# A change to a kernel

A Trainium2 kernel in Tile. Each change is traced through the code before it is run; then its result is given, and at the end why.

## The reference

~~~python
import numpy as np
def setup_inputs():
    batch, seq_len, hidden_dim = 8, 1024, 1024
    intermediate_dim = 4 * hidden_dim
    return {
        "x": np.random.randn(batch, seq_len, hidden_dim).astype(np.float32),
        "w1": np.random.randn(hidden_dim, intermediate_dim).astype(np.float32),
        "w2": np.random.randn(intermediate_dim, hidden_dim).astype(np.float32),
    }
def reference(x: np.ndarray, w1: np.ndarray, w2: np.ndarray) -> np.ndarray:
    h = x @ w1
    h = 0.5 * h * (1 + np.tanh(np.sqrt(2 / np.pi) * (h + 0.044715 * h ** 3)))
    return (h @ w2).astype(np.float32)
import numpy as _np_drawn
_drawn = setup_inputs
def setup_inputs():
    _np_drawn.random.seed(129880786)
    return _drawn()
~~~

## The kernel

This version passes the check below.

~~~python
from contextlib import ExitStack
import concourse.bass as bass
import concourse.tile as tile
from concourse import bass_utils, mybir
from concourse.masks import make_identity
from concourse._compat import with_exitstack
F32 = mybir.dt.float32
DT = mybir.dt.float16
GT = mybir.dt.float16
GELU = mybir.ActivationFunctionType.Gelu_apprx_tanh
ADD = mybir.AluOpType.add
SUB = mybir.AluOpType.subtract
P = 128
B_TERMS = {
    1: ("11", SUB, "22"),
    2: ("11", None, None),
    3: ("12", ADD, "22"),
    4: ("21", ADD, "11"),
    5: ("22", None, None),
    6: ("11", ADD, "12"),
    7: ("21", ADD, "22"),
}
A_TERMS = {
    1: ("11", "22"),
    2: ("21", "22"),
    3: ("11", None),
    4: ("22", None),
    5: ("12", "11"),
    6: ("21", "11"),
    7: ("12", "22"),
}
SUMS = (4, 1, 3, 7, 6)
PLAIN = (2, 5)
BLOCKS = ("21", "11", "22", "12")
INNER = (6, 7)
ORDER = (4, 5, 1, 2, 3, 7, 6)
@with_exitstack
def kernel_body(
    ctx: ExitStack,
    tc: tile.TileContext,
    x: bass.AP,
    w1: bass.AP,
    w2: bass.AP,
    out: bass.AP,
):
    nc = tc.nc
    x2 = x.flatten_outer_dims()
    out2 = out.flatten_outer_dims()
    T, H = x2.shape
    _, I = w1.shape
    _, O = w2.shape
    SB = 1024
    HT = SB // 2
    NSB = T // SB
    KH = H // P // 2
    NI = I // P // 2
    OH = O // 2
    NQ = HT // P
    QC = 4
    QW = QC * P
    up = ctx.enter_context(tc.tile_pool(name="up", bufs=26))
    gp = ctx.enter_context(tc.tile_pool(name="gp", bufs=1))
    gcp = ctx.enter_context(tc.tile_pool(name="gcp", bufs=4))
    tp = ctx.enter_context(tc.tile_pool(name="tp", bufs=10))
    consts = ctx.enter_context(tc.tile_pool(name="consts", bufs=1))
    dram = ctx.enter_context(tc.tile_pool(name="dram", bufs=1, space=bass.MemoryType.DRAM))
    xdram = ctx.enter_context(tc.tile_pool(name="xdram", bufs=2, space=bass.MemoryType.DRAM))
    pp = ctx.enter_context(tc.tile_pool(name="pp", bufs=8, space=bass.MemoryType.PSUM))
    w1v = w1.rearrange("(k p) (b i) -> b p k i", p=P, b=2)
    w2v = w2.rearrange("(a c p) (b o) -> b a p c o", a=2, p=P, b=2)
    w1_d = [dram.tile([P, 7, KH * QW], DT, name=f"w1_d{q}") for q in range(NI // QC)]
    raw_d = [dram.tile([P, 4, KH * QW], DT, name=f"raw_d{q}") for q in range(NI // QC)]
    in_d = {m: dram.tile([P, 7, NI // 2, OH // 2], DT, name=f"in_d{m}") for m in INNER}
    w2_d = [dram.tile([P, 7, QC * OH], DT, name=f"w2_d{q}") for q in range(NI // QC)]
    raw2_d = [dram.tile([P, 4, QC * OH], DT, name=f"raw2_d{q}") for q in range(NI // QC)]
    def psum():
        return pp.tile([P, HT], F32, name="ps")
    def temp():
        return tp.tile([P, HT], F32, name="tmp")
    def unit(rows, cols):
        return up.tile([P, rows, cols], DT, name="u")
    def tt(out, in0, in1, op):
        nc.vector.tensor_tensor(out=out, in0=in0, in1=in1, op=op)
    def flat(t):
        return t.rearrange("p a b -> p (a b)")
    def load_in_order(out, in_, **kw):
        return tc.keep_in_program_order(nc.sync.dma_start(out=out, in_=in_, **kw))
    def pool_copy(out, in_):
        pool_last[0] = nc.gpsimd.tensor_copy(out=out, in_=in_)
    pool_last = [None]
    def make_sum(ops, m, raw, rows, cols, sl=slice(None)):
        u, op, v = B_TERMS[m]
        if op is None:
            ops[m] = raw[u]
            return
        if m not in ops:
            ops[m] = unit(rows, cols)
        tt(ops[m][:, :, sl], raw[u][:, :, sl], raw[v][:, :, sl], op)
    def cast_in(dst, src, cast, staged=False):
        if staged:
            st = up.tile([P] + list(dst.shape[1:]), F32, name="u")
        else:
            st = gcp.tile([P] + list(dst.shape[1:]), F32, name="gc")
        load_in_order(st, src)
        cast(out=dst, in_=st)
    def raw_units(rows, cols, bs=(1, 2)):
        return {f"{a}{b}": unit(rows, cols) for b in bs for a in (2, 1)}
    class MadeQuad:
        def __init__(self, q, first):
            self.q, self.first, self.ops = q, first, {}
            self.raw = raw_units(KH, QW)
            for m in PLAIN:
                self.ops[m] = self.raw[B_TERMS[m][0]]
            if not first:
                for b, t in self.raw.items():
                    nc.sync.dma_start(out=flat(t), in_=raw_d[q][:, BLOCKS.index(b), :])
        def load(self):
            for b, t in self.raw.items():
                k0 = (int(b[0]) - 1) * KH
                for k in range(0, KH, 2):
                    cast_in(
                        t[:, k:k + 2, :],
                        w1v[int(b[1]) - 1, :, k0 + k:k0 + k + 2, self.q * QW:(self.q + 1) * QW],
                        nc.scalar.copy if k else pool_copy,
                    )
        def load_cols(self, c, n):
            cs = slice(c * P, (c + n) * P)
            kn = 2 * KH // n
            for b in range(2):
                cast = (nc.scalar.copy, pool_copy)[b]
                for k in range(2 * KH - kn, -1, -kn):
                    st = gcp.tile([P, kn, n * P], F32, name="gc")
                    load_in_order(st, w1v[b, :, k:k + kn, cs])
                    for a in range(k // KH, (k + kn) // KH):
                        cast(
                            out=self.raw[f"{a + 1}{b + 1}"][:, :, cs],
                            in_=st[:, a * KH - k:(a + 1) * KH - k, :],
                        )
            return cs
        def sum(self, m, sl=slice(None)):
            make_sum(self.ops, m, self.raw, KH, QW, sl)
            if not self.first:
                nc.gpsimd.dma_start(out=w1_d[self.q][:, m - 1, :], in_=flat(self.ops[m]))
        def keep_raw(self):
            for b, t in self.raw.items():
                load_in_order(raw_d[self.q][:, BLOCKS.index(b), :], flat(t))
    def load_ops(d, raw, ms, rows, cols):
        ops = {}
        for m in ms:
            t = unit(rows, cols)
            src = raw[:, BLOCKS.index(B_TERMS[m][0]), :] if m in PLAIN else d[:, m - 1, :]
            nc.sync.dma_start(out=flat(t), in_=src)
            ops[m] = t
        return ops
    class XOps(dict):
        def __init__(self, blocks):
            self.blocks = blocks
            self[3], self[4] = blocks["11"], blocks["22"]
        def make(self, *ms):
            for m in ms:
                u, v = A_TERMS[m]
                self[m] = unit(KH, HT)
                tt(self[m], self.blocks[u], self.blocks[v], SUB)
    def x_blocks():
        return {b: unit(KH, HT) for b in ("22", "21", "12", "11")}
    def x_first():
        identity = consts.tile([P, P], F32, name="identity")
        make_identity(nc, identity)
        blocks = x_blocks()
        xs = XOps(blocks)
        for a in (1, 0):
            for q in range(NQ):
                r0 = a * HT + q * P
                xn = up.tile([P, 2, HT], F32, name="u")
                load_in_order(flat(xn), x2[r0:r0 + P, :])
                for k in (1, 0):
                    ps = psum()
                    for j in range(KH):
                        nc.tensor.matmul(
                            ps[:, j * P:(j + 1) * P],
                            lhsT=xn[:, k, j * P:(j + 1) * P],
                            rhs=identity,
                            is_transpose=True,
                            start=(j == 0),
                            stop=(j == KH - 1),
                        )
                    eng = nc.vector.tensor_copy if k == 0 else nc.scalar.copy
                    eng(
                        out=blocks[f"{a + 1}{k + 1}"][:, :, q * P:(q + 1) * P],
                        in_=ps.rearrange("p (j t) -> p j t", t=P),
                    )
            if a:
                xs.make(2)
        return xs
    def x_cast(s, after):
        xb = xdram.tile([SB, H], DT, name="xb")
        with tc.issue_after(after.ins):
            for q in range(0, SB, P):
                nc.gpsimd.dma_start(out=xb[q:q + P, :], in_=x2[s * SB + q:s * SB + q + P, :])
        return xb
    def x_transpose(xb, dma):
        blocks = x_blocks()
        for b, t in blocks.items():
            a, k = int(b[0]) - 1, int(b[1]) - 1
            for j in range(KH):
                dma(
                    t[:, j, :],
                    xb[a * HT:(a + 1) * HT, (k * KH + j) * P:(k * KH + j + 1) * P],
                    transpose=True,
                )
        return blocks
    def matmul1(xs, sb):
        g = {b: gp.tile([P, NI, HT], GT, name=f"g{b}") for b in ("11", "12", "21", "22")}
        def product(bank, w, m, first, last):
            ops, cs = w
            for k in range(KH):
                nc.tensor.matmul(
                    bank,
                    lhsT=ops[m][:, k, cs],
                    rhs=xs[m][:, k, :],
                    start=(first and k == 0),
                    stop=(k == KH - 1),
                    skip_group_check=not first,
                )
        def gelu(b, c, src):
            nc.scalar.activation(out=g[b][:, c, :], in_=src, func=GELU)
        late = None
        def finish(c, w, q, s2):
            product(q, w, 6, False, True)
            c22 = temp()
            tt(c22, q, s2, ADD)
            gelu("22", c, c22)
        quads = []
        def ahead(q, step):
            if q == NI // QC:
                return
            if sb > 1:
                if step == 0:
                    quads.append(load_ops(w1_d[q], raw_d[q], ORDER, KH, QW))
                return
            if step == 0:
                quad = MadeQuad(q, sb == 0)
                quads.append(quad)
                if sb == 0:
                    quad.load()
                    quads[q - 1].keep_raw()
            for m in ((), (4,), (1, 3), (7, 6))[step]:
                quads[q].sum(m)
        if sb == 0:
            quads.append(MadeQuad(0, True))
            xs.make(5)
            cs = quads[0].load_cols(0, 1)
            quads[0].sum(4, cs)
            for m in (1, 3, 7, 6):
                if m != 3:
                    xs.make(m)
                quads[0].sum(m, cs)
            for c, n in ((1, 1), (2, 2)):
                cs = quads[0].load_cols(c, n)
                for m in SUMS:
                    quads[0].sum(m, cs)
        else:
            for step in range(QC):
                ahead(0, step)
        for c in range(NI):
            q, j = divmod(c, QC)
            if j == 0:
                ahead(q + 1, 0)
            w = (quads[q] if sb > 1 else quads[q].ops, slice(j * P, (j + 1) * P))
            pb, qb = psum(), psum()
            product(pb, w, 4, True, False)
            v = temp()
            nc.scalar.copy(out=v, in_=pb)
            product(qb, w, 5, True, False)
            u = temp()
            tt(u, v, qb, SUB)
            if late is not None:
                finish(*late)
            rb = psum()
            product(rb, w, 1, True, False)
            s = temp()
            tt(s, u, rb, ADD)
            product(pb, w, 2, False, True)
            gelu("21", c, pb)
            s2 = temp()
            tt(s2, s, pb, SUB)
            product(qb, w, 3, False, False)
            gelu("12", c, qb)
            product(rb, w, 7, False, True)
            c11 = temp()
            tt(c11, u, rb, ADD)
            gelu("11", c, c11)
            late = (c, w, qb, s2)
            if j:
                ahead(q + 1, j)
        finish(*late)
        return g, quads[-1]
    def store(sb, b, q, src):
        r0 = sb * SB + (int(b[0]) - 1) * HT + q * P
        o0 = (int(b[1]) - 1) * OH
        queue = nc.gpsimd if sb < NSB - 1 else nc.sync
        return queue.dma_start(out=out2[r0:r0 + P, o0:o0 + OH], in_=src)
    def matmul2_made(sb, g, keep_w1):
        raw = {b: [] for b in BLOCKS}
        sums = {}
        blocks = None
        def bring(bs, staged):
            for q in range(NI // QC):
                for b in bs:
                    t = unit(QC, OH)
                    raw[b].append(t)
                    if sb:
                        nc.sync.dma_start(out=flat(t), in_=raw2_d[q][:, BLOCKS.index(b), :])
                        continue
                    for j in range(0, QC, 2):
                        c = q * QC + j
                        cast_in(
                            t[:, j:j + 2, :],
                            w2v[int(b[1]) - 1, int(b[0]) - 1, :, c:c + 2, :],
                            pool_copy,
                            staged,
                        )
                if q == 0 and keep_w1 is not None and "11" in bs:
                    keep_w1()
        def keep(bs):
            if sb == 0:
                for b in bs:
                    for q in range(NI // QC):
                        load_in_order(raw2_d[q][:, BLOCKS.index(b), :], flat(raw[b][q]))
        def add(m):
            u, op, v = B_TERMS[m]
            sums[m] = []
            for q in range(NI // QC):
                t = unit(QC, OH)
                tt(t, raw[u][q], raw[v][q], op)
                sums[m].append(t)
                if sb:
                    nc.gpsimd.dma_start(out=w2_d[q][:, m - 1, :], in_=flat(t))
        def pieces(m):
            return raw[B_TERMS[m][0]] if m in PLAIN else sums[m]
        def copy_out(b, q, ps):
            c = temp()
            nc.scalar.copy(out=c, in_=ps)
            return store(sb, b, q, c), c
        v, c21 = {}, {}
        pb, qb, rb = [], [], []
        bring(("11", "21"), False)
        add(4)
        for q, ps in product2(g, 4, pieces(4), pb, True, True):
            v[q] = temp()
            nc.scalar.copy(out=v[q], in_=ps)
        bring(("22",), True)
        if sb == 0:
            xb = x_cast(1, pool_last[0])
        keep(("11", "21"))
        for q, ps in product2(g, 2, pieces(2), pb, False):
            _, c21[q] = copy_out("21", q, ps)
        add(1)
        u, d = halves()[1], halves()[1]
        for q, ps in product2(g, 5, pieces(5), qb, True):
            tt(u[q], v[q], ps, SUB)
            tt(d[q], u[q], c21[q], SUB)
        add(7)
        bring(("12",), True)
        for q, ps in product2(g, 1, pieces(1), rb, True):
            tt(d[q], d[q], ps, ADD)
        if sb == 0:
            blocks = x_transpose(xb, load_in_order)
        keep(("22", "12"))
        for q, ps in product2(g, 7, pieces(7), rb, False):
            c = temp()
            tt(c, u[q], ps, ADD)
            store(sb, "11", q, c)
        if sb:
            split_inner(7, pieces(7))
        add(3)
        add(6)
        for q, ps in product2(g, 3, pieces(3), qb, False):
            copy_out("12", q, ps)
        for q, ps in product2(g, 6, pieces(6), qb, False):
            c = temp()
            tt(c, d[q], ps, ADD)
            last = store(sb, "22", q, c)
        if sb:
            split_inner(6, pieces(6))
        return last, blocks
    def split_inner(m, pieces):
        def block(k, b, h):
            return pieces[2 * k + h][:, :, b * OH // 2:(b + 1) * OH // 2]
        for j in ORDER:
            u, op, v = B_TERMS[j]
            d = in_d[m][:, j - 1]
            t = None if op is None else unit(NI // 2, OH // 2)
            for h in range(2):
                cs = slice(h * QC, (h + 1) * QC)
                x0 = block(int(u[0]) - 1, int(u[1]) - 1, h)
                if op is None:
                    nc.gpsimd.dma_start(out=d[:, cs, :], in_=x0)
                else:
                    tt(t[:, cs, :], x0, block(int(v[0]) - 1, int(v[1]) - 1, h), op)
            if op is not None:
                nc.gpsimd.dma_start(out=d, in_=t)
    def inner_x(m, g):
        u, v = A_TERMS[m]
        x = {}
        for b in ("22", "12", "11", "21"):
            a, k = int(b[0]) - 1, int(b[1]) - 1
            at = (slice(None), slice(k * NI // 2, (k + 1) * NI // 2), slice(a * HT // 2, (a + 1) * HT // 2))
            x[b] = unit(NI // 2, HT // 2)
            tt(x[b], g[u][at], g[v][at], SUB)
        return x
    def inner_product(m, x, acc):
        HK, HO = NI // 2, OH // 2
        y = {}
        for j in ORDER:
            y[j] = unit(HK, HO)
            nc.sync.dma_start(out=y[j], in_=in_d[m][:, j - 1])
        def product(j, bank, first):
            u, v = A_TERMS[j]
            if v is None:
                t = x[u]
            else:
                t = gcp.tile([P, HK, HT // 2], GT, name="gc")
                tt(t, x[u], x[v], SUB)
            for i in range(2):
                for c in range(HK):
                    nc.tensor.matmul(
                        bank[:, i * HO:(i + 1) * HO],
                        lhsT=t[:, c, i * P:(i + 1) * P],
                        rhs=y[j][:, c, :],
                        start=(first and i == 0 and c == 0),
                        stop=(c == HK - 1),
                        skip_group_check=not first or i > 0,
                    )
        def part(b):
            a, o = int(b[0]) - 1, int(b[1]) - 1
            return acc[a][:, :, o * HO:(o + 1) * HO]
        def pair(t):
            return t.rearrange("p (i n) -> p i n", i=2)
        pb, qb, rb = psum(), psum(), psum()
        product(4, pb, True)
        v = temp()
        nc.scalar.copy(out=v, in_=pb)
        product(5, qb, True)
        u = temp()
        tt(u, v, qb, SUB)
        nc.gpsimd.tensor_tensor(out=part("11"), in0=part("11"), in1=pair(u), op=ADD)
        product(1, rb, True)
        s = temp()
        tt(s, u, rb, ADD)
        product(2, pb, False)
        s2 = temp()
        tt(s2, s, pb, SUB)
        nc.gpsimd.tensor_tensor(out=part("22"), in0=part("22"), in1=pair(s2), op=ADD)
        tt(part("21"), part("21"), pair(pb), ADD)
        product(3, qb, False)
        tt(part("12"), part("12"), pair(qb), ADD)
        product(7, rb, False)
        tt(part("11"), part("11"), pair(rb), ADD)
        product(6, qb, False)
        tt(part("22"), part("22"), pair(qb), ADD)
    def product2(g, m, pieces, banks, first, by_chunk=False):
        u, v = A_TERMS[m]
        def mm(q, a, c):
            nc.tensor.matmul(
                banks[q],
                lhsT=a,
                rhs=pieces[c // QC][:, c % QC, :],
                start=(first and c == 0),
                stop=(c == NI - 1),
                skip_group_check=not first,
            )
        if first:
            banks.extend(psum() for _ in range(NQ))
        if by_chunk:
            for c0 in range(0, NI, QC):
                for q in range(NQ):
                    for c in range(c0, c0 + QC):
                        mm(q, g[u][:, c, q * P:(q + 1) * P], c)
                    if c0 + QC == NI:
                        yield q, banks[q]
            return
        for q in range(NQ):
            cols = slice(q * P, (q + 1) * P)
            a = g[u][:, :, cols]
            if v is not None:
                a = gcp.tile([P, NI, P], GT, name="gc")
                tt(a, g[u][:, :, cols], g[v][:, :, cols], SUB)
            for c in range(NI):
                mm(q, a[:, c, :], c)
            yield q, banks[q]
    def halves():
        tiles = [up.tile([P, 2, OH], F32, name="u") for _ in range(2)]
        return tiles, [tiles[q // 2][:, q % 2, :] for q in range(NQ)]
    def matmul2(sb, g):
        def product(m, banks, first):
            pieces = [load_ops(w2_d[q], raw2_d[q], (m,), QC, OH)[m] for q in range(NI // QC)]
            return product2(g, m, pieces, banks, first)
        v = {}
        pb, qb, rb = [], [], []
        for q, ps in product(4, pb, True):
            v[q] = temp()
            nc.scalar.copy(out=v[q], in_=ps)
        u2, u = halves()
        x6 = inner_x(6, g)
        for q, ps in product(5, qb, True):
            tt(u[q], v[q], ps, SUB)
        d2, d = halves()
        for q, ps in product(2, pb, False):
            c21 = temp()
            nc.scalar.copy(out=c21, in_=ps)
            store(sb, "21", q, c21)
            tt(d[q], u[q], ps, SUB)
        inner_product(6, x6, d2)
        x7 = inner_x(7, g)
        for q, ps in product(3, qb, False):
            c12 = temp()
            nc.scalar.copy(out=c12, in_=ps)
            store(sb, "12", q, c12)
            tt(d[q], d[q], ps, ADD)
        for q, ps in product(1, rb, True):
            tt(u[q], u[q], ps, ADD)
            tt(d[q], d[q], ps, ADD)
            store(sb, "22", q, d[q])
        inner_product(7, x7, u2)
        for q in range(NQ):
            last = store(sb, "11", q, u[q])
        return last
    warm = consts.tile([P, 1], F32, name="warm")
    nc.vector.memset(warm, 0.0)
    nc.scalar.activation(out=warm, in_=warm, func=GELU)
    xs = x_first()
    for sb in range(NSB):
        g, quad = matmul1(xs, sb)
        if sb and sb + 1 < NSB:
            blocks = x_transpose(x_cast(sb + 1, last), nc.sync.dma_start)
        if sb == 0:
            last, blocks = matmul2_made(sb, g, quad.keep_raw)
        elif sb == 1:
            last, _ = matmul2_made(sb, g, None)
        else:
            last = matmul2(sb, g)
        if sb + 1 < NSB:
            xs = XOps(blocks)
            xs.make(5, 1, 2, 7, 6)
_INS = ['x', 'w1', 'w2']
_OUTS = [((8, 1024, 1024), 'float32')]
def kernel(**inputs):
    import numpy as _np
    import concourse.bacc as _bacc
    import concourse.tile as _tile
    from concourse import mybir as _mybir
    from concourse.bass_utils import run_bass_kernel_spmd as _run
    nc = _bacc.Bacc("TRN2", target_bir_lowering=False, num_devices=1)
    arrays, args = {}, []
    for name in _INS:
        a = _np.ascontiguousarray(inputs[name])
        if a.dtype.kind in "iu":
            a = a.astype(_np.int64)
        arrays[f"in_{name}_dram"] = a
        args.append(nc.dram_tensor(f"in_{name}_dram", a.shape, _mybir.dt.from_np(a.dtype), kind="ExternalInput").ap())
    for i, (shape, dtype) in enumerate(_OUTS):
        dt = _mybir.dt.from_np(_np.dtype(dtype))
        args.append(nc.dram_tensor(f"out_{i}_dram", shape, dt, kind="ExternalOutput").ap())
    with _tile.TileContext(nc) as tc:
        kernel_body(tc, *args)
    r = _run(nc, [arrays], core_ids=[0])
    got = tuple(r.results[0][f"out_{i}_dram"] for i in range(len(_OUTS)))
    return got[0]
~~~

## The check

Each version is built for the chip and then run in the instruction-level simulator with its race detector on. The run must end, and the outputs must be finite and agree with the reference within bounds. A version can fail by a data race, a semaphore race, a deadlock, NaN or inf, wrong values, a read of memory that it has not written, or a refusal by the build. The simulator fills memory that was never written with NaN and refuses most reads of bytes that still belong to an earlier tile. Tile gives a tile its slot at its first write; tiles of one tag take their slots in the order in which the code first writes them, while other ready work may be reordered; a deadlock over slots is found when the kernel is built. The race detector takes semaphore waits and drains, with what follows from them, as order. Queue order serves between TensorE's matmuls and transposes, except in the row-tile case below; on another engine it does not order a compute instruction's write after an earlier compute instruction's read, whatever the distance. It also counts as data races, when nothing orders them, two engines on one PSUM bank and 32-partition quadrant, reads included; two matmuls from different row tiles of one tiling mode into one bank and quadrant; and two Pool instructions in which different Q7 cores both read or both write the same 16 partitions, the cores being counted from each operand's start partition. A wait on an engine's compute instruction covers its earlier compute instructions. Most reads of SBUF or PSUM bytes last written under another tensor's name are refused, padding included.

## Change 1, to the kernel above

~~~diff
--- before.py
+++ after.py
@@ -96,6 +96,7 @@
         if m not in ops:
             ops[m] = unit(rows, cols)
         tt(ops[m][:, :, sl], raw[u][:, :, sl], raw[v][:, :, sl], op)
+    gelu_last = [None]
     def cast_in(dst, src, cast, staged=False):
         if staged:
             st = up.tile([P] + list(dst.shape[1:]), F32, name="u")
@@ -106,8 +107,8 @@
     def raw_units(rows, cols, bs=(1, 2)):
         return {f"{a}{b}": unit(rows, cols) for b in bs for a in (2, 1)}
     class MadeQuad:
-        def __init__(self, q, first):
-            self.q, self.first, self.ops = q, first, {}
+        def __init__(self, q, first, store):
+            self.q, self.store, self.ops = q, store, {}
             self.raw = raw_units(KH, QW)
             for m in PLAIN:
                 self.ops[m] = self.raw[B_TERMS[m][0]]
@@ -139,7 +140,7 @@
             return cs
         def sum(self, m, sl=slice(None)):
             make_sum(self.ops, m, self.raw, KH, QW, sl)
-            if not self.first:
+            if self.store:
                 nc.gpsimd.dma_start(out=w1_d[self.q][:, m - 1, :], in_=flat(self.ops[m]))
         def keep_raw(self):
             for b, t in self.raw.items():
@@ -223,7 +224,7 @@
                     skip_group_check=not first,
                 )
         def gelu(b, c, src):
-            nc.scalar.activation(out=g[b][:, c, :], in_=src, func=GELU)
+            gelu_last[0] = nc.scalar.activation(out=g[b][:, c, :], in_=src, func=GELU)
         late = None
         def finish(c, w, q, s2):
             product(q, w, 6, False, True)
@@ -234,12 +235,12 @@
         def ahead(q, step):
             if q == NI // QC:
                 return
-            if sb > 1:
+            if sb > 2:
                 if step == 0:
                     quads.append(load_ops(w1_d[q], raw_d[q], ORDER, KH, QW))
                 return
             if step == 0:
-                quad = MadeQuad(q, sb == 0)
+                quad = MadeQuad(q, sb == 0, sb == 2)
                 quads.append(quad)
                 if sb == 0:
                     quad.load()
@@ -247,7 +248,7 @@
             for m in ((), (4,), (1, 3), (7, 6))[step]:
                 quads[q].sum(m)
         if sb == 0:
-            quads.append(MadeQuad(0, True))
+            quads.append(MadeQuad(0, True, False))
             xs.make(5)
             cs = quads[0].load_cols(0, 1)
             quads[0].sum(4, cs)
@@ -266,7 +267,7 @@
             q, j = divmod(c, QC)
             if j == 0:
                 ahead(q + 1, 0)
-            w = (quads[q] if sb > 1 else quads[q].ops, slice(j * P, (j + 1) * P))
+            w = (quads[q] if sb > 2 else quads[q].ops, slice(j * P, (j + 1) * P))
             pb, qb = psum(), psum()
             product(pb, w, 4, True, False)
             v = temp()
@@ -303,21 +304,23 @@
     def matmul2_made(sb, g, keep_w1):
         raw = {b: [] for b in BLOCKS}
         sums = {}
-        blocks = None
-        def bring(bs, staged):
+        def late_copy(out, in_):
+            with tc.issue_after(gelu_last[0].ins):
+                nc.scalar.copy(out=out, in_=in_)
+        def bring(bs, cast, staged):
             for q in range(NI // QC):
                 for b in bs:
                     t = unit(QC, OH)
                     raw[b].append(t)
                     if sb:
-                        nc.sync.dma_start(out=flat(t), in_=raw2_d[q][:, BLOCKS.index(b), :])
+                        load_in_order(flat(t), raw2_d[q][:, BLOCKS.index(b), :])
                         continue
                     for j in range(0, QC, 2):
                         c = q * QC + j
                         cast_in(
                             t[:, j:j + 2, :],
                             w2v[int(b[1]) - 1, int(b[0]) - 1, :, c:c + 2, :],
-                            pool_copy,
+                            cast,
                             staged,
                         )
                 if q == 0 and keep_w1 is not None and "11" in bs:
@@ -327,11 +330,11 @@
                 for b in bs:
                     for q in range(NI // QC):
                         load_in_order(raw2_d[q][:, BLOCKS.index(b), :], flat(raw[b][q]))
-        def add(m):
+        def add(m, over=None):
             u, op, v = B_TERMS[m]
             sums[m] = []
             for q in range(NI // QC):
-                t = unit(QC, OH)
+                t = unit(QC, OH) if over is None else raw[over][q]
                 tt(t, raw[u][q], raw[v][q], op)
                 sums[m].append(t)
                 if sb:
@@ -342,47 +345,42 @@
             c = temp()
             nc.scalar.copy(out=c, in_=ps)
             return store(sb, b, q, c), c
-        v, c21 = {}, {}
+        u, d = {}, {}
         pb, qb, rb = [], [], []
-        bring(("11", "21"), False)
+        bring(("11", "21"), pool_copy, False)
         add(4)
         for q, ps in product2(g, 4, pieces(4), pb, True, True):
-            v[q] = temp()
-            nc.scalar.copy(out=v[q], in_=ps)
-        bring(("22",), True)
-        if sb == 0:
-            xb = x_cast(1, pool_last[0])
-        keep(("11", "21"))
+            u[q] = temp()
+            nc.vector.tensor_copy(out=u[q], in_=ps)
+        bring(("22",), late_copy, True)
+        bring(("12",), late_copy, True)
+        keep(("21", "22", "11", "12"))
         for q, ps in product2(g, 2, pieces(2), pb, False):
-            _, c21[q] = copy_out("21", q, ps)
+            at, d[q] = copy_out("21", q, ps)
+            if q == 1:
+                xb = x_cast(sb + 1, at)
         add(1)
-        u, d = halves()[1], halves()[1]
         for q, ps in product2(g, 5, pieces(5), qb, True):
-            tt(u[q], v[q], ps, SUB)
-            tt(d[q], u[q], c21[q], SUB)
-        add(7)
-        bring(("12",), True)
+            tt(u[q], u[q], ps, SUB)
+            tt(d[q], u[q], d[q], SUB)
+        add(7, over="21")
+        blocks = x_transpose(xb, load_in_order)
         for q, ps in product2(g, 1, pieces(1), rb, True):
             tt(d[q], d[q], ps, ADD)
-        if sb == 0:
-            blocks = x_transpose(xb, load_in_order)
-        keep(("22", "12"))
-        for q, ps in product2(g, 7, pieces(7), rb, False):
-            c = temp()
-            tt(c, u[q], ps, ADD)
-            store(sb, "11", q, c)
         if sb:
             split_inner(7, pieces(7))
-        add(3)
-        add(6)
+        for q, ps in product2(g, 7, pieces(7), rb, False):
+            tt(u[q], u[q], ps, ADD)
+            store(sb, "11", q, u[q])
+        add(3, over="22")
+        add(6, over="11")
+        if sb:
+            split_inner(6, pieces(6))
         for q, ps in product2(g, 3, pieces(3), qb, False):
             copy_out("12", q, ps)
         for q, ps in product2(g, 6, pieces(6), qb, False):
-            c = temp()
-            tt(c, d[q], ps, ADD)
-            last = store(sb, "22", q, c)
-        if sb:
-            split_inner(6, pieces(6))
+            tt(d[q], d[q], ps, ADD)
+            last = store(sb, "22", q, d[q])
         return last, blocks
     def split_inner(m, pieces):
         def block(k, b, h):
@@ -532,13 +530,11 @@
     xs = x_first()
     for sb in range(NSB):
         g, quad = matmul1(xs, sb)
-        if sb and sb + 1 < NSB:
-            blocks = x_transpose(x_cast(sb + 1, last), nc.sync.dma_start)
-        if sb == 0:
-            last, blocks = matmul2_made(sb, g, quad.keep_raw)
-        elif sb == 1:
-            last, _ = matmul2_made(sb, g, None)
+        if sb < 2:
+            last, blocks = matmul2_made(sb, g, None if sb else quad.keep_raw)
         else:
+            if sb + 1 < NSB:
+                blocks = x_transpose(x_cast(sb + 1, last), nc.sync.dma_start)
             last = matmul2(sb, g)
         if sb + 1 < NSB:
             xs = XOps(blocks)
~~~

### Trace

1. Hunks in order.
- `gelu_last = [None]`: a new closure cell.
- `MadeQuad`: takes `store`, and `sum` tests `self.store`.
- `gelu` records its instruction.
- `ahead` and `w`: thresholds move from `sb > 1` to `sb > 2`, with storing at sb 2 (`w1_d`, `raw_d`, tag `u`).
- `bring`: takes a `cast`; sb 1 loads are kept in order; `late_copy` runs on ScalarE.
- `add(m, over)`: may write into `raw[over]`.
- Body of `matmul2_made`: `u`, `d` become `tmp` tiles, `halves` goes, `keep`, `x_cast`, `x_transpose`, `split_inner` move.
- Driver: sb 0 and 1 get `blocks` from `matmul2_made`; later ones transpose before `matmul2`.

2. Sizes: KH=4, NI=16, QC=4, OH=512, NQ=4, NSB=8. A `u` tile is 4·512·2 = 4096 B, and a staged F32 [128,2,512] is also 4096 B. No pool or tile size grows, so SBUF space does not change.

3. Who writes `w1_d` before its first read? For sb 1, `MadeQuad(q, False, False)` loads `raw_d` and sums without storing. For sb 2, `MadeQuad(q, False, True)` loads `raw_d` and runs `sum` for 4, 1, 3, 7, 6, each issuing `out=w1_d[self.q][:, m - 1, :]`. From sb 3, `load_ops` reads those five and takes 2 and 5 from `raw_d`. All four quads are stored: `ahead(0, step)` plus `ahead(q + 1, ...)`. `raw_d` itself is filled in sb 0 by `quads[q - 1].keep_raw()` for quads 0 to 2 and `quad.keep_raw` for quad 3. At sb 2, `w` takes `quads[q].ops`, matching `MadeQuad`. No read precedes its write.

4. Does sb 2 with MadeQuads fit 26 slots? The xs tiles in use are 11, 22 and five differences, 7 in all, once blocks 21 and 12 have been consumed by `make`. Two quads cost 9 each (4 raw, 5 sums). That gives 25. Raw 12 and 21 leave once their sums are done, so the peak eases. It fits.

5. Aliased sums. `add(7, over="21")` computes raw21 = raw21 + raw22. Earlier readers of raw21 are `add(4)` (21+11) and the sb 0 `keep`; no plain product uses it. `add(3, over="22")` gives raw22 = 12 + 22; earlier readers are `add(1)`, product 5 and `add(7)`, all traced before. `add(6, over="11")` gives raw11 = 11 + 12; 12 is never overwritten, and `add(1)`, `add(4)` and product 2 on raw11 come earlier. Is a generator still to run with old `pieces`? Each `for q, ps in product2(...)` is exhausted before the next `add`, so its matmuls are traced with old contents. WAR edges to TensorE, DMA and VectorE readers come from the access history. The in-place add is element on element, with no shifted overlap. The values survive.

6. Algebra. With bank contents P4, then P4+P2: u = P4, d = P4+P2. At product 5: `tt(u[q], u[q], ps, SUB)` gives P4−P5, then `tt(d[q], u[q], d[q], SUB)` gives −P5−P2. Product 1 adds P1 to d. Product 7 leaves P1+P7 in rb, so u becomes P4−P5+P1+P7, stored as block 11. Product 3 leaves P5+P3 for block 12; product 6 leaves P5+P3+P6, so d = P1−P2+P3+P6. These equal the old results. The write of d waits for the store of block 21, a DMA read of the same tile.

7. Is `tmp` (10 slots) enough? u takes 4 and d 4, live to products 7 and 6. Two remain at product 3 for `copy_out("12")`, plus u's four once their stores finish. Each copy frees on its own store, which depends on nothing later. Matmul1's leftover temps (s2, c22, c11) all end in gelus independent of product 4. The next matmul1's first temp waits only for stores already issued. No cycle.

8. `u` slots, sb 0. First writes run: raw 11 and 21 (8), sum4 (4), then stage and raw22 alternating, stage and raw12, sum1 (4), x (4). At the end of matmul1 xs holds 7 and the last quad 9, so 10 are free for the first 8; sum4 then waits on slots matmul1 frees by itself. Can the last quad's raw be stuck? `keep_raw` sits in the in-order sync chain after the q=0 loads only, which need two raw units and `gc` slots that Pool frees. Then raw 16 + sum4 4 = 20, leaving 6 for stages. Sum4 ends with product 4, so raw 16 + sum1 4 + x 4 = 24. Product 2 needs raw11, already there. It closes.

9. ScalarE order: `with tc.issue_after(gelu_last[0].ins)` adds an edge from each late copy to gelu("22",15), traced earlier and set by `finish(*late)`. That gelu depends only on matmul1. The 16 late copies need stage loads and slots from step 8, none of them dependent on `copy_out`. The edge points backwards, to work that needs none of the late copies, so no cycle appears. `late_copy(out, in_)` matches `cast(out=dst, in_=st)`.

10. The sync chain in sb 0: loads of 22 and 12, then 16 keeps, then transposes. The keeps read raw tiles filled by casts; the transposes need `xb`. `x_cast(sb + 1, at)` hangs behind the q=1 store of block 21, a GpSimd DMA since sb < 7, so `at.ins` is on the engine that issues the casts. Product 2 needs no transpose result. Casting DMAs from GpSimd are legal, as the Trainium skill's DMA page requires SWDGE for casts; the transposes stay on sync, two-byte dtype, into SBUF.

11. sb 1. Loads read `raw2_d`, stored for all four blocks by `keep(("21","22","11","12"))`. `split_inner(7)` runs after `add(7)` and reads sums[7]; `split_inner(6)` follows `add(6)`. Slot peak at the first: 24 plus transient t tiles, two at a time, freed by GpSimd DMAs; sum1 frees four more after product 1, which does not need t. `in_d` is read first at sb 2. `w2_d` gets 4, 1, 7, 3, 6 from `add`, with 2 and 5 in `raw2_d`.

12. PSUM: pb 4 + qb 4 fill 8 banks; rb takes pb's after `copy_out("21")`. Moving the pb copy to `nc.vector.tensor_copy` is a legal fp32 PSUM read. The following product 2 writes the same bank; the PSUM page makes an overlap of two engines on one bank and quadrant an error, and Tile's bank tracking orders that pair.

13. Driver: for sb 2 to 6 `blocks` is set under `else`; `last` from sb 1 is a GpSimd store. For sb 7 no transpose and no `xs` follow. `xb` is always bound at q == 1.

14. Weighing: no fault was found. The riskiest access is the overwrite of raw21, raw22 and raw11 by `add(..., over=...)`; the line order, with each overwrite after the earlier readers of its tile, closes it. The remaining doubt is slot ordering in tag `u`, where the peak is 24 of 26 plus transients. The forecast is a pass.

Verdict before the run: it passes the check (chance of passing: 86 in 100).

### Result

The version passed the check. It also gave the right result on a Trainium2 chip.

## Why change 1 passed

A near version deadlocked:

~~~text
DeadlockException: Deadlock detected!
Tile u_3220 (needed by I-3221, InstTensorTensor from kernel.py::83) is waiting for a slot of tag 'u' (without tag= or offset=, a tile's tag is its name) of pool 'up' (bufs=26); all of that tag's slots are held by u_2804, u_2805, u_2806, u_2807, u_2824, u_2828, u_2832, u_2836, u_2928, u_2930, u_2932, u_2934, u_3020, u_3023, u_3026, u_3029, u_3034, u_3035, u_3120, u_3123, u_3126, u_3129, u_3132, u_3134, u_3136, u_3138.
If the tiles on a line above must be live at the same time, raise bufs= for their tag or give some of them another tag.
  line 580, in kernel: with _tile.TileContext(nc) as tc:
~~~

From that version to this one (the hunks that bear on the fault; 16 others are left out):

~~~diff
--- before.py
+++ after.py
@@ -33,5 +33,5 @@
 PLAIN = (2, 5)
 BLOCKS = ("21", "11", "22", "12")
-INNER = (6, 1, 7)
+INNER = (6, 7)
 ORDER = (4, 5, 1, 2, 3, 7, 6)
 @with_exitstack
@@ -328,9 +331,9 @@
                     for q in range(NI // QC):
                         load_in_order(raw2_d[q][:, BLOCKS.index(b), :], flat(raw[b][q]))
-        def add(m):
+        def add(m, over=None):
             u, op, v = B_TERMS[m]
             sums[m] = []
             for q in range(NI // QC):
-                t = unit(QC, OH)
+                t = unit(QC, OH) if over is None else raw[over][q]
                 tt(t, raw[u][q], raw[v][q], op)
                 sums[m].append(t)
@@ -343,47 +346,40 @@
             nc.scalar.copy(out=c, in_=ps)
             return store(sb, b, q, c), c
-        v, c21 = {}, {}
+        u, d = {}, {}
         pb, qb, rb = [], [], []
-        bring(("11", "21"), False)
+        bring(("11", "21"), pool_copy, False)
         add(4)
         for q, ps in product2(g, 4, pieces(4), pb, True, True):
-            v[q] = temp()
-            nc.scalar.copy(out=v[q], in_=ps)
-        bring(("22",), True)
-        if sb == 0:
-            xb = x_cast(1, pool_last[0])
-        keep(("11", "21"))
+            u[q] = temp()
+            nc.vector.tensor_copy(out=u[q], in_=ps)
+        bring(("22",), late_copy, True)
+        bring(("12",), late_copy, True)
+        keep(("21", "22", "11", "12"))
         for q, ps in product2(g, 2, pieces(2), pb, False):
-            _, c21[q] = copy_out("21", q, ps)
+            at, d[q] = copy_out("21", q, ps)
+            if q == 1:
+                xb = x_cast(sb + 1, at)
         add(1)
-        u, d = halves()[1], halves()[1]
         for q, ps in product2(g, 5, pieces(5), qb, True):
-            tt(u[q], v[q], ps, SUB)
-            tt(d[q], u[q], c21[q], SUB)
-        add(7)
-        bring(("12",), True)
+            tt(u[q], u[q], ps, SUB)
+            tt(d[q], u[q], d[q], SUB)
+        add(7, over="21")
+        blocks = x_transpose(xb, load_in_order)
         for q, ps in product2(g, 1, pieces(1), rb, True):
             tt(d[q], d[q], ps, ADD)
         if sb:
-            split_inner(1, pieces(1))
-        if sb == 0:
-            blocks = x_transpose(xb, load_in_order)
-        keep(("22", "12"))
+            split_inner(7, pieces(7))
         for q, ps in product2(g, 7, pieces(7), rb, False):
-            c = temp()
-            tt(c, u[q], ps, ADD)
-            store(sb, "11", q, c)
+            tt(u[q], u[q], ps, ADD)
+            store(sb, "11", q, u[q])
+        add(3, over="22")
+        add(6, over="11")
         if sb:
-            split_inner(7, pieces(7))
-        add(3)
-        add(6)
+            split_inner(6, pieces(6))
         for q, ps in product2(g, 3, pieces(3), qb, False):
             copy_out("12", q, ps)
         for q, ps in product2(g, 6, pieces(6), qb, False):
-            c = temp()
-            tt(c, d[q], ps, ADD)
-            last = store(sb, "22", q, c)
-        if sb:
-            split_inner(6, pieces(6))
+            tt(d[q], d[q], ps, ADD)
+            last = store(sb, "22", q, d[q])
         return last, blocks
     def split_inner(m, pieces):
@@ -548,11 +531,9 @@
     for sb in range(NSB):
         g, quad = matmul1(xs, sb)
-        if sb and sb + 1 < NSB:
-            blocks = x_transpose(x_cast(sb + 1, last), nc.sync.dma_start)
-        if sb == 0:
-            last, blocks = matmul2_made(sb, g, quad.keep_raw)
-        elif sb == 1:
-            last, _ = matmul2_made(sb, g, None)
+        if sb < 2:
+            last, blocks = matmul2_made(sb, g, None if sb else quad.keep_raw)
         else:
+            if sb + 1 < NSB:
+                blocks = x_transpose(x_cast(sb + 1, last), nc.sync.dma_start)
             last = matmul2(sb, g)
         if sb + 1 < NSB:
~~~

The place to compare is the `u` slots (26) at sb 1's first `split_inner`. Held there: raw 11, 22 and 12 (12), sum 7 written into raw21 by `add(7, over="21")` (4), and the next x blocks (4), 20 in all. Sum 1 makes 24 but is freed when product 1 and its `w2_d` store end, since only these two read it and neither needs `t`; `u` and `d` are `tmp` tiles. So `t` finds a slot.

The near version's message fits the same point. Counting names onward from u_2804 (inferred, but it reproduces all 26) gives: u_2804 to u_2807 the x blocks, transposed before `matmul2_made`; u_2824 to u_2836 raw11; u_2928 to u_2934 raw22; u_3020 to u_3029 sum 1; u_3034 and u_3035 the `d` of `halves()`; u_3120 to u_3129 sum 7; u_3132 to u_3138 raw12. u_3220 is then the first `t` of `split_inner(1, pieces(1))`, written by I-3221. Sum 1 is kept for that very split, sum 7 for a later one, and the raws for `add(3)` and `add(6)`, whose own new tiles come later still. The rule is stated under the check: tiles of one tag are first written in code order. The passing kernel before had no `split_inner(1)`, so sum 1 left after product 1.

The trace in hindsight. Step 11 decided it: it counts 24 plus transient `t` tiles and notes that sum 1 frees four after product 1, which does not need `t`. That is the point where the near version stuck. Step 7 moves `u` and `d` to `tmp` and counts 4 + 4 of 10, and step 8's 24 for sb 0 recounts. No step's conclusion is false, but step 5 leaves sb 0's `keep` out of the earlier readers of raw22 and raw11; it is traced before both overwrites, so the conclusion stands. Step 14 names the `over=` overwrite as the riskiest access, although the near run shows slots to be the tight place; it does keep slot order as its remaining doubt. The pass settles that doubt for this version, and the chip run gave the right result.

To carry over. When a change adds or moves a consumer that allocates from a full tag, list every tile of that tag still live at its first write, and check that at least one is freed by work that needs neither the new tile nor a tile of that tag first written later in code order.
